# A change to a kernel

A Trainium2 kernel in Tile. Each change is traced through the code before it is run; then its result is given, and at the end why.

## The inputs

From the reference program:

~~~python
D_MODEL = 1024
BATCH = 1
SEQ = 1024
DEPTH = 1
DA_HEADS = 8
DA_HEAD_DIM = 64
DA_V_DIM = 2 * DA_HEAD_DIM
DA_QK_WIDTH = 2 * DA_HEADS * DA_HEAD_DIM
DA_WIDTH = DA_HEADS * DA_V_DIM
GLA_HEADS = 4
GLA_K_DIM = 128
GLA_V_DIM = 256
GLA_QK_WIDTH = GLA_HEADS * GLA_K_DIM
GLA_WIDTH = GLA_HEADS * GLA_V_DIM
GLA_GATE_RANK = 16
GLA_GATE_NORMALIZER = 16.0
GLA_CHUNK = 64
MIX_WIDTH = DA_WIDTH + GLA_WIDTH
Q_BLOCK = 128
NORM_EPS = 1e-6
IN_SPLITS = (DA_QK_WIDTH, DA_QK_WIDTH, DA_WIDTH, DA_WIDTH,
             GLA_QK_WIDTH, GLA_QK_WIDTH, GLA_WIDTH, GLA_WIDTH, GLA_GATE_RANK)
IN_WIDTH = sum(IN_SPLITS)
kernel_name = "hymba_diffattn_gla_sandwich"
_drawn_inputs = setup_inputs
def setup_inputs(seed: int = 0) -> dict:
    key = jax.random.key(seed)
    ks = jax.random.split(key, 14)
    f32 = jnp.float32
    L = DEPTH
    return {
        "x": jax.random.normal(ks[0], (BATCH, SEQ, D_MODEL), f32),
        "pre_norm_g": 1.0 + 0.02 * jax.random.normal(ks[1], (L, D_MODEL), f32),
        "post_norm_g": 1.0 + 0.02 * jax.random.normal(ks[2], (L, D_MODEL), f32),
        "w_in": jax.random.normal(ks[3], (L, D_MODEL, IN_WIDTH), f32) * D_MODEL ** -0.5,
        "w_gk_up": jax.random.normal(ks[4], (L, GLA_GATE_RANK, GLA_QK_WIDTH), f32) * GLA_GATE_RANK ** -0.5,
        "b_gk": 0.01 * jax.random.normal(ks[5], (L, GLA_QK_WIDTH), f32),
        "lambda_q1": 0.1 * jax.random.normal(ks[6], (L, DA_HEAD_DIM), f32),
        "lambda_k1": 0.1 * jax.random.normal(ks[7], (L, DA_HEAD_DIM), f32),
        "lambda_q2": 0.1 * jax.random.normal(ks[8], (L, DA_HEAD_DIM), f32),
        "lambda_k2": 0.1 * jax.random.normal(ks[9], (L, DA_HEAD_DIM), f32),
        "attn_subln_g": 1.0 + 0.02 * jax.random.normal(ks[10], (L, DA_V_DIM), f32),
        "gla_norm_g": 1.0 + 0.02 * jax.random.normal(ks[11], (L, GLA_V_DIM), f32),
        "w_out": jax.random.normal(ks[12], (L, MIX_WIDTH, D_MODEL), f32) * MIX_WIDTH ** -0.5,
    }
def setup_inputs(seed=0):
    import zlib
    import numpy as np
    out = dict(_drawn_inputs(seed))
    spreads = {}
    factors = {'post_norm_g': 3.944,
     'b_gk': 8.0,
     'lambda_q1': 4.685,
     'lambda_k2': 8.0,
     'attn_subln_g': 5.6,
     'gla_norm_g': 5.111}
    for name, (base, spread) in spreads.items():
        noise = np.random.default_rng([zlib.crc32(name.encode()), seed]).standard_normal(out[name].shape)
        drawn = base * np.exp(spread * noise) if base else spread * noise
        out[name] = __import__('jax').numpy.asarray(drawn.astype(out[name].dtype))
    for name, factor in factors.items():
        out[name] = (out[name] * factor).astype(out[name].dtype)
    return out
~~~

## The kernel

This version passes the check below. Parts that the changes do not touch are left out, as marked.

~~~python
from contextlib import ExitStack, nullcontext
import concourse.bass as bass
import concourse.tile as tile
from concourse import mybir
from concourse.masks import make_identity
from concourse._compat import with_exitstack
F32 = mybir.dt.float32
F32R = mybir.dt.float32r
AF = mybir.ActivationFunctionType
ALU = mybir.AluOpType
PSUM = bass.MemoryType.PSUM
P = 128
S = 1024
D = 1024
NT = S // P
KT = D // P
HB = 4
DA_HEADS = 8
GLA_HEADS = 4
EPS = 1e-6
BIG = 1e30
LAM_INIT = 0.2
QA, KA, VA, GA, QB, KB, VB, GB, GKL = 0, 1024, 2048, 3072, 4096, 4608, 5120, 6144, 7168
GK_RANK = 16
QSCALE = 128.0 ** -0.5
# ... lines 26 to 43 left out
):
    nc = tc.nc
    act, dve, pool, pe, sp = nc.scalar, nc.vector, nc.gpsimd, nc.tensor, nc.sync
    def fp(t):
        return t.bitcast(F32)
    def cols(half):
        return slice(half * 512, half * 512 + 512)
    const = ctx.enter_context(tc.tile_pool(name="const", bufs=1))
    pre_g = const.tile([P, KT], F32, name="pre_g")
    ident = const.tile([P, P], F32, name="ident")
    make_identity(nc, ident)
    eps_t = const.tile([P, 1], F32, name="eps_t")
    pool.memset(eps_t, EPS)
    ones = const.tile([P, P], F32R, name="ones")
    pool.memset(fp(ones), 1.0)
    NZ = 512
    maskt = const.tile([P, NZ + P], F32, name="maskt")
# ... lines 61 to 65 left out
    dsteps = [const.tile([P, NT], F32, name=f"dstep{g}") for g in range(GLA_HEADS)]
    bgk = const.tile([P, GLA_HEADS], F32, name="bgk")
    sub_g = const.tile([P, 1], F32, name="sub_g")
    gla_g = const.tile([P, 2], F32, name="gla_g")
    lam = const.tile([P, 1], F32, name="lam")
    lams = const.tile([P, 2], F32, name="lams")
# ... lines 72 to 81 left out
    mixe = tc.dram_tile([NT, 2, P, 8, P], F32, name="mixe")
    wod = [tc.dram_tile([2, P, D], F32, name=f"wo{e}_d") for e in range(2 * D // P)]
    yd = [[tc.dram_tile([P, 512], F32, name=f"y{st}{dh}_d") for dh in range(2)] for st in range(NT)]
    psum = ctx.enter_context(tc.tile_pool(name="psum", bufs=1, space=PSUM))
    def bank(i, shape, name):
        return psum.tile(shape, F32, tag=f"b{i}", name=name)
    free = list(range(8))
    def take_bank(shape, name):
        i = free.pop(0)
        return bank(i, shape, name), i
    def mm(*a, **k):
        tc.keep_in_program_order(pe.matmul(*a, **k))
    def tr(dst, src):
        tc.keep_in_program_order(pe.transpose(dst, src, ident))
    edge = ctx.enter_context(tc.tile_pool(name="edge", bufs=1, side="right"))
    pool.memset(edge.tile([P, 120], F32, name="edge"), 0.0)
    hw = ctx.enter_context(tc.tile_pool(name="hw", bufs=1, side="right", reuse_waits="tile"))
    hpool_cm = tc.tile_pool(name="hpool", bufs=1, side="right")
    hpool = hpool_cm.__enter__()
    H = {}
    def block(n):
        if n not in H:
            pool_h, pieces = (hpool, 1) if n in ("s3", "s4") else (hw, 2)
            H[n] = [
                [
                    pool_h.tile(
                        [P, HB // pieces, 512], F32R, tag=f"{n}_{part}{i}", name=f"{n}_{part}"
                    )
                    for i in range(pieces)
                ]
                for part in ("hi", "lo")
            ]
        return H[n]
    def at(part, j):
        per = HB // len(part)
        return part[j // per][:, j % per]
    for n in ("h11", "h12"):
        block(n)
    kp = ctx.enter_context(tc.tile_pool(name="kp", bufs=1))
    ap_cm = tc.tile_pool(name="ap", bufs=1)
    ap = ap_cm.__enter__()
    def t2k(tag, bufs, name, dt=F32, shape=(P, 512)):
        return ap.tile(list(shape), dt, tag=tag, name=name, bufs=bufs)
    def t_c(name, dt=F32):
        return t2k("c", 4, name, dt)
    def t_st(name, dt=F32):
        return t2k("st", 4, name, dt)
    pairs = [("VB", g, VB + 256 * g) for g in range(4)]
    pairs += [("KA", 0, KA), ("QB", 0, QB), ("KB", 0, KB), ("GB", 0, GB)]
    pairs += [("QB", 2, QB + 256), ("KB", 2, KB + 256)]
    pairs += [("GB", g, GB + 256 * g) for g in range(1, 4)]
    pairs += [("QA", 0, QA)]
    pairs += [(n, h, c + h * P) for h in (2, 4) for n, c in (("KA", KA), ("QA", QA))]
    pairs += [("GA", g, GA + g * P) for g in range(0, DA_HEADS, 2)]
    VALS = (len(pairs), len(pairs) + 1)
    pairs += [("VA", t, VA) for t in (0, 2)]
    pairs += [("KA", 6, KA + 768), ("QA", 6, QA + 768)]
    def wide(p):
        return pairs[p][0] == "VB"
    raws = {}
    def load_raw(p, halves=(0, 1)):
        if p >= len(pairs):
            return
        if p in VALS:
            return load_values("b11")
        c0 = pairs[p][2]
        for kh in halves:
            if kh not in raws.setdefault(p, {}):
                r = ap.tile([P, HB, 256], F32, tag="raw", name="w_raw", bufs=4)
                rows = slice(kh * 512, kh * 512 + 512)
                sp.dma_start(r, w_in[0, rows, c0 : c0 + 256].rearrange("(k p) c -> p k c", p=P))
                raws[p][kh] = r
    value_raws = {}
    def load_values(name):
        if name not in value_raws:
            c0 = VA + (name[2] == "2") * 512
            r0 = (name[1] == "2") * 512
            value_raws[name] = []
            for i, tag in enumerate({"b12": ("q0", "k0"), "b22": ("k1", "q1")}.get(name, ("raw",) * 2)):
                if tag == "raw":
                    r = ap.tile([P, 2, 512], F32, tag=tag, name="v_raw", bufs=4)
                else:
                    r = kp.tile([P, 2, 512], F32, tag=tag, name="v_raw")
                rows = slice(r0 + i * 256, r0 + i * 256 + 256)
                sp.dma_start(r, w_in[0, rows, c0 : c0 + 512].rearrange("(k p) c -> p k c", p=P))
                value_raws[name].append(r)
    EARLY = 5
    order = [(0, 1), (1, 1), (0, 2), (1, 2), (2, 1), (3, 1), (2, 2), (3, 2), (4, 1), (4, 2)]
    n_early = len(order)
    y, z = len(pairs) - 2, len(pairs) - 1
    groups = []
    for p in range(VALS[0]):
        if wide(p) and p % 2:
            groups[-1].append(p)
        else:
            groups.append([p])
    for prev, group in zip([[]] + groups, groups):
        for n in (1, 2, 5, 6, 4, 7):
            if (group[0], n) not in order[:n_early]:
                order += [(p, n) for p in group]
            if n == (7 - len(group) if group[0] < EARLY else 1 if group[0] == 10 else 2):
                order += [(p, 3) for p in prev]
    i = order.index((1, 4))
    order[i : i + 2] = order[i + 1], order[i]
    va, vb = VALS
    order += [(va, 1), (va - 1, 3), (vb, 1)] + [(p, n) for n in (2, 5, 6, 7, 4, 3) for p in VALS]
    order += [(y, 1), (y, 2), (y, 5), (z, 1), (z, 2), (z, 5), (y, 6), (z, 6), (y, 4)]
    order += [(y, 7), (z, 4), (z, 7), (y, 3), (z, 3)]
    LEAD = 8
    ws, ws_wide, early = {}, {}, {}
    def load_early(p):
        c0 = pairs[p][2]
        if wide(p):
            early[p] = [kp.tile([P, HB, 256], F32, tag=f"ks{i}", name="w_early") for i in range(2)]
        else:
            r = kp.tile([P, 2, HB, P], F32, tag="ks0", name="w_early")
            early[p] = [r[:, 0], r[:, 1]]
        for kh, r in enumerate(early[p]):
            rows = slice(kh * 512, kh * 512 + 512)
            n = 256 if wide(p) else P
            sp.dma_start(r, w_in[0, rows, c0 : c0 + n].rearrange("(k p) c -> p k c", p=P))
    def prepare(i):
        if i >= len(order) or i in ws:
            return
        if i < 4:
            act_ins, dve_ins = normed[0][:2]
            with tc.issue_after(act_ins.ins), tc.issue_after(dve_ins.ins):
                make_weights(i)
        else:
            make_weights(i)
    def fetch_raw(p, n, i):
        if not wide(p):
            load_raw(p)
            if i >= n_early:
                load_raw(p + 1)
        elif p == 0:
            load_raw(0)
            if n == 4:
                load_raw(2, (0,))
                load_raw(3, (0,))
            elif n == 7:
                load_raw(3, (1,))
        else:
            if n == 5:
                load_raw(2, (1,))
            elif n == 4:
                load_raw(4, (0,))
            elif n == 7:
                load_raw(4, (1,))
    def value_weights(n):
        for name in {1: ("b11", "b21"), 2: ("b12",), 5: ("b22",), 3: ()}.get(n, ()):
            load_values(name)
        if n in (7, 4):
            load_raw(y if n == 7 else z)
        b11, b12, b21, b22 = (value_raws.get(name) for name in ("b11", "b12", "b21", "b22"))
        src = {1: b11, 2: b21, 5: b11, 6: b11, 7: b12, 4: b21, 3: b22}[n]
        sums = {5: ((b11, b12),), 6: ((b11, b22), (b21, b21)), 7: ((b12, b22),)}.get(n, ())
        for dst, a in sums:
            for i in range(2):
                dve.tensor_tensor(dst[i], a[i], (b12 if n == 7 else b11)[i], ALU.subtract)
        his, los = [], []
        for i in range(2):
            his.append(ap.tile([P, 2, 512], F32R, tag="ring", name="w", bufs=NRING))
            act.copy(his[i], src[i])
        for i in range(2):
            los.append(ap.tile([P, 2, 512], F32R, tag="ring", name="w", bufs=NRING))
            dve.tensor_tensor(los[i], src[i], fp(his[i]), ALU.subtract)
        return his, los
    def make_weights(i):
        p, n = order[i]
        if (wide(p) and p % 2) or p == VALS[1]:
            ws[i] = ws_wide[p - 1, n]
            return
        if p in VALS:
            ws[i] = ws_wide[p, n] = value_weights(n)
            return
        if p in early and n < 3:
            src = early[p][n - 1]
        else:
            fetch_raw(p, n, i)
            if wide(p):
                (b11, b21), (b12, b22) = ([raws[q].get(kh) for kh in range(2)] for q in (p, p + 1))
            else:
                top, bot = raws[p][0], raws[p][1]
                b11, b12 = top[:, :, :P], top[:, :, P:]
                b21, b22 = bot[:, :, :P], bot[:, :, P:]
            def sub(dst, a, b):
                dve.tensor_tensor(dst, a, b, ALU.subtract)
                return dst
            if n == 5:
                src = sub(b11, b12, b11)
            elif n == 6:
                src = sub(b11, b22, b11)
            elif n == 4:
                src = sub(b21, b21, b11)
            elif n == 7:
                src = sub(b12, b22, b12)
            else:
                src = {1: b11, 2: b21, 3: b22}[n]
        if wide(p):
            w = [ap.tile([P, HB, 256], F32R, tag="ring", name="w", bufs=NRING) for _ in range(2)]
            ws_wide[p, n] = w
        else:
            w2 = ap.tile([P, 2, HB, P], F32R, tag="ring", name="w", bufs=NRING)
            w = [w2[:, 0], w2[:, 1]]
        act.copy(w[0], src)
        dve.tensor_tensor(w[1], src, fp(w[0]), ALU.subtract)
        ws[i] = w
    LEFT = {1: "h11", 2: "h12", 3: "s4", 4: "h22", 5: "s1", 6: "s2", 7: "s3"}
    NRING = 5
    def multiply(i, ps, start):
        p, n = order[i]
        hi, lo = H[LEFT[n]]
        w = ws.pop(i)
        if not wide(p):
            for j, (a, b) in enumerate(((0, hi), (1, hi), (0, lo))):
                for k in range(HB):
                    mm(
                        ps, w[a][:, k, :], at(b, k),
                        start=(start and j == 0 and k == 0), stop=(j == 2 and k == HB - 1),
                        skip_group_check=not start,
                    )
            return
        for j, (a, b) in enumerate(((0, hi), (1, hi), (0, lo))):
            for k in range(HB):
                for t in range(2):
                    c = (p % 2 * 2 + t) * P
                    mm(
                        ps[:, t * 256 : t * 256 + 256], at(b, k)[:, c : c + P], w[a][:, k, :],
                        start=(start and j == 0 and k == 0 and t == 0),
                        stop=(j == 2 and k == HB - 1), skip_group_check=True,
                    )
    def multiply_values(i, pss, start):
        p, n = order[i]
        hi, lo = H[LEFT[n]]
        w = ws.pop(i)
        for j, (a, b) in enumerate(((0, hi), (0, lo), (1, hi))):
            for k in range(HB):
                for u, ps in enumerate(pss):
                    c = ((p - VALS[0]) * 2 + u) * P
                    mm(
                        ps, at(b, k)[:, c : c + P], w[a][k // 2][:, k % 2, :],
                        start=(start and j == 0 and k == 0), stop=(j == 2 and k == HB - 1),
                        skip_group_check=True,
                    )
    decs = {}
    def take(kind, n, half, unit, c):
        cs = cols(half)
        if kind in ("QA", "KA"):
            h = n + unit
            ending = made[0] > len(order) - LEAD
            if ending and order[made[0] - 1][1] == 7:
                raw = ap.tile([P, 2, 512], F32R, tag="raw", name="qk_st", bufs=4)
                hi, lo = raw[:, 0], raw[:, 1]
            else:
                hi, lo = t_st("qk_hi", F32R), c.bitcast(F32R)
            scale = -0.125 if kind == "QA" else 1.0
            act.activation(hi, c, AF.Copy, scale=scale)
            dve.scalar_tensor_tensor(lo, c, scale, fp(hi), ALU.mult, ALU.subtract)
            d = qk_d["q" if kind == "QA" else "k"][h]
            for t, src in enumerate((hi, lo)):
                for m in range(2):
                    ins = sp.dma_start(d[m, t, :, cs], fp(src)[64 * m : 64 * m + 64])
                    if ending:
                        tc.keep_in_program_order(ins)
        elif kind in ("GA", "GB"):
            g = t_st("g")
            act.activation(g, c, AF.Exp, scale=-1.0)
            act.activation(g, g, AF.Ln, bias=1.0)
            act.activation(g, g, AF.Exp, scale=-1.0)
            dve.tensor_tensor(c, c, g, ALU.mult)
            d = g_d[n + unit] if kind == "GA" else gg_d[n][unit]
            sp.dma_start(d[:, cs], c)
        elif kind == "QB":
            g = n + unit
            e_q, _ = decs[g]
            qd = t_st("gqd")
            dve.scalar_tensor_tensor(c, c, QSCALE, e_q[:, cs], ALU.mult, ALU.mult)
            dve.tensor_tensor(
                qd.rearrange("p (n i) -> p n i", i=P),
                c.rearrange("p (n i) -> p n i", i=P),
                dsteps[g][:, half * 4 : half * 4 + 4].unsqueeze(2).to_broadcast([P, 4, P]),
                ALU.mult,
            )
            for t, src in enumerate((c, qd)):
                sp.dma_start(gq_d[g][t, :, cs], src)
        else:
            g = n + unit
            dve.tensor_tensor(c, c, decs[g][1][:, cs], ALU.mult)
            sp.dma_start(gq_d[g][2, :, cs], c)
    def take_values(p, half, unit, p0, p1):
        n = pairs[p - p % 2][1]
        tiles = slice(half * 4 + p % 2 * 2, half * 4 + p % 2 * 2 + 2)
        p0, p1 = (t.rearrange("p (n u c) -> p u n c", u=2, c=P) for t in (p0, p1))
        st = t_st("gv_st").rearrange("p (u n c) -> p u n c", u=2, c=P)
        dve.tensor_tensor(st, p0, p1, ALU.add)
        for u in range(2):
            sp.dma_start(gv_d[n + unit][u, :, tiles, :], st[:, u])
    def take_heads(tile, unit, p0, p1):
        c, hi = t_c("c"), t_st("v_hi", F32R)
        lo = c.bitcast(F32R)
        dve.tensor_tensor(c, p0, p1, ALU.add)
        act.copy(hi, c)
        dve.tensor_tensor(lo, c, fp(hi), ALU.subtract)
        for t, src in enumerate((hi, lo)):
            sp.dma_start(
                v_d[unit][:, t, :, tile, :].rearrange("u p c -> p u c"),
                fp(src).rearrange("p (u c) -> p u c", c=P),
            )
    sums = {}
    def step_values(i):
# ... lines 393 to 395 left out
        if n in (1, 2, 5, 4):
            for b in state:
                b[name], b["i" + name] = take_bank([P, 512], name)
        multiply_values(i, [b[name] for b in state], n not in (6, 7, 3))
        if n == 7:
            s3 = kp.tile([P, 2, 512], F32, tag="ks1" if p == VALS[0] else "ks0", name="s3")
# ... lines 402 to 417 left out
    def step(i):
# ... lines 419 to 422 left out
        def snap(k, ps):
            other = k == "s3" and (wide(p) or p >= len(pairs) - 2)
            b[k] = t_c("s") if other else t2k("s", 4, "s")
            act.copy(b[k], ps)
# ... lines 427 to 430 left out
        ps = b[name]
        multiply(i, ps, n not in (6, 7, 3))
        def done(half, unit, p0, p1):
            if wide(p):
                return take_values(p, half, unit, p0, p1)
            c = t_c("c")
            dve.tensor_tensor(c, p0, p1, ALU.add)
            take(kind, m, half, unit, c)
# ... lines 439 to 455 left out
    def t_dec(name):
        dec_n[0] += 1
        return kp.tile([P, S], F32, tag=("k0", "k1", "q0", "q1")[dec_n[0] % 4], name=name)
    xs, x2 = [], []
    def load_x(st):
        if st < 4:
            if st % 2 == 0:
                tag = ("s3_hi0", "s3_lo0")[st // 2]
                x2.append(hpool.tile([P, 2, D], F32, tag=tag, name="x2"))
            xt = x2[-1][:, st % 2, :]
        else:
            xt = t_dec("xt")
        sp.dma_start(xt, x[0, st * P : (st + 1) * P, :])
        xs.append(xt)
    def scale_x(st, cs, engine=pool):
        x_cs = xs[st][:, cs]
        return engine.tensor_scalar(x_cs, x_cs, norms[st], 1.0, ALU.mult, ALU.mult)
    norms, normed = {}, []
    def norm_x(*sts):
        n = len(sts)
        ssq = const.tile([P, 4, n], F32, tag=f"ssq{sts[0]}", name="ssq", bufs=1)
        for i, st in enumerate(sts):
            junk = hw.tile([P, D], F32, tag=("s2_hi0", "s2_lo0")[st % 2], name="junk")
# ... lines 479 to 504 left out
    def put(ps, k, dst, j):
        hi, lo = dst
        act.activation(at(hi, j), ps, AF.Copy, scale=pre_g[:, k : k + 1])
        dve.scalar_tensor_tensor(
            at(lo, j), ps, pre_g[:, k : k + 1], fp(at(hi, j)), ALU.mult, ALU.subtract
        )
    f1 = [hpool.tile([P, HB, 512], F32, tag=f"s4_{n}0", name=f"f1{n}") for n in ("hi", "lo")]
# ... lines 512 to 525 left out
    def parts(n, j, f):
        hi, lo = block(n)
        act.copy(at(hi, j), f)
        dve.tensor_tensor(at(lo, j), f, fp(at(hi, j)), ALU.subtract)
# ... lines 530 to 553 left out
    def wo_step(n):
        if n in (1, 6) and wo_open:
# ... lines 556 to 560 left out
            else:
                los = [
                    (slice(c, c + 256), ap.tile([P, 256], F32R, tag="gu", name="wo_lo", bufs=5))
# ... lines 564 to 570 left out
        if n in (1, 6) and wo_todo and not wo_open:
            e, dh = wo_todo.pop(0)
            raw = ap.tile([P, 512], F32, tag="t4", name="wo_raw", bufs=1)
# ... lines 574 to 579 left out
    def go(n):
        for _ in range(n):
            i = made[0]
            if i == len(order):
                return
            made[0] = i + 1
            for a in range(4):
                prepare(i + a)
            step(i)
            if order[i][0] >= EARLY and order[i][0] not in VALS:
                wo_step(order[i][1])
            for _ in range(2 if order[i][0] in VALS else 1):
                if fill and next(fill[0], 0) == 0:
                    fill.pop(0)
    prepare(0)
    first(0)
    for i in range(1, 4):
        prepare(i)
    go(1)
    first(1)
    go(2)
    norm_x(4, 5)
    norm_x(6, 7)
    go(1)
    for j in range(HB):
        blocks(j)
        go(1)
    go(2)
    s4 = [kp.tile([P, 2, 512], F32, tag=f"k{i}", name="s4") for i in range(2)]
    for j in range(HB):
        dve.tensor_tensor(s4[j // 2][:, j % 2], f1[1][:, j], f1[0][:, j], ALU.subtract)
    for j in range(HB):
        parts("s4", j, s4[j // 2][:, j % 2])
    gkl = kp.tile([P, S], F32R, tag="ks0", name="gkl")
    ku = kp.tile([P, 2, 512], F32R, tag="ks1", name="ku")
    up, keep = ku[:, 0], fp(ku)[:, 1]
    def low_rank():
        R = GK_RANK
        pool.memset(keep, 1.0)
        pool.memset(keep.rearrange("p (c i) -> p c i", i=64)[:, :, 0:1], 0.0)
        gk_up = t_c("gk_up")[:R]
        sp.dma_start(gk_up, w_gk_up[0])
        wl2 = kp.tile([P, KT + HB, 64], F32R, tag="q0", name="wl2")
        wd = t_c("wd").rearrange("p (k r) -> p k r", r=R)
        wd, wl = wd[:, KT : KT + HB], wd[:, :KT]
        sp.dma_start(wl, w_in[0, :, GKL : GKL + GK_RANK].rearrange("(k p) c -> p k c", p=P))
        pool.memset(fp(wl2), 0.0)
        dve.tensor_tensor(wd, wl[:, HB:], wl[:, :HB], ALU.subtract)
        for dst, src in ((wl2[:, :KT], wl), (wl2[:, KT:], wd)):
            dve.tensor_copy(dst[:, :, :R], src)
            dve.tensor_tensor(dst[:, :, 32 : 32 + R], src, fp(dst[:, :, :R]), ALU.subtract)
        pool.memset(fp(gkl), 0.0)
        pool.memset(fp(up), 0.0)
        dve.tensor_copy(up[0:R], gk_up)
        dve.tensor_copy(up[32 : 32 + R], gk_up)
        dve.tensor_tensor(up[64 : 64 + R], gk_up, fp(up[0:R]), ALU.subtract)
        dve.tensor_tensor(up[96 : 96 + R], gk_up, fp(up[0:R]), ALU.subtract)
        go(2)
        for half in range(2):
            cs = cols(half)
            ps, i = take_bank([P, 512], "gkl_ps")
            terms = ((0, "h11"), (HB, "h12")) if half == 0 else ((0, "s1"), (KT, "h22"))
            for part in range(2):
                for o, n in terms:
                    for k in range(HB):
                        mm(
                            ps[:64], wl2[:, o + k, :], at(H[n][part], k),
                            start=(part == 0 and o == 0 and k == 0),
                            stop=(part == 1 and o != 0 and k == HB - 1),
                        )
            free.append(i)
            low = t_c("low")[:R]
            act.copy(low, ps[32 : 32 + R])
            dve.tensor_tensor(low, low, ps[:R], ALU.add)
            dve.tensor_copy(gkl[0:R, cs], low)
            dve.tensor_copy(gkl[64 : 64 + R, cs], low)
            dve.tensor_tensor(gkl[32 : 32 + R, cs], low, fp(gkl[0:R, cs]), ALU.subtract)
            dve.tensor_tensor(gkl[96 : 96 + R, cs], low, fp(gkl[0:R, cs]), ALU.subtract)
            go(1)
    def decay(g):
        b, t = t_dec("b"), t_dec("t")
        for half in range(2):
            cs = cols(half)
            ps, i = take_bank([P, 512], "gk")
            mm(ps, up[:, g * P : (g + 1) * P], gkl[:, cs], start=True, stop=True)
            act.activation(t[:, cs], ps, AF.Abs, bias=bgk[:, g : g + 1])
            dve.tensor_scalar(b[:, cs], ps, bgk[:, g : g + 1], 0.0, ALU.add, ALU.min)
            free.append(i)
        act.activation(t, t, AF.Exp, scale=-1.0)
        act.activation(t, t, AF.Ln, bias=1.0)
        dve.tensor_tensor(t, b, t, ALU.subtract)
        for half in range(2):
            cs = cols(half)
            dve.tensor_tensor_scan(b[:, cs], keep, t[:, cs], 0.0, ALU.mult, ALU.add)
        b4 = b.rearrange("p (n c i) -> p n c i", c=2, i=64)
        dstep = dsteps[g]
        last = const.tile([P, NT, 2], F32, tag="last", name="last", bufs=2)
        dve.tensor_copy(last, b4[:, :, :, 63])
        dve.tensor_tensor(
            b4[:, :, 0, :], b4[:, :, 0, :],
            last[:, :, 0:1].to_broadcast([P, NT, 64]), ALU.subtract,
        )
        dve.tensor_copy(dstep[:, 0:1], last[:, 0, 0:1])
        dve.tensor_tensor(dstep[:, 1:], last[:, 1:, 0], last[:, :-1, 1], ALU.add)
        act.activation(dstep, dstep, AF.Exp, scale=1.0 / 16)
        act.activation(t, b, AF.Exp, scale=-1.0 / 16)
        act.activation(b, b, AF.Exp, scale=1.0 / 16)
        decs[g] = b, t
    go(6)
    sp.dma_start(bgk, b_gk[0].rearrange("(t p) -> p t", p=P))
    low_rank()
    go(9)
    decay(0)
    go(7)
    decay(1)
    sp.dma_start(sub_g, attn_subln_g[0].rearrange("(p o) -> p o", o=1))
    dve.tensor_scalar(sub_g, sub_g, 1.0 - LAM_INIT, None, ALU.mult)
    sp.dma_start(gla_g, gla_norm_g[0].rearrange("(t p) -> p t", p=P))
    lam4 = t_c("lam4").rearrange("p (a b) -> p a b", b=128)[:, :, :64]
    for i, src in enumerate((lambda_q1, lambda_k1, lambda_q2, lambda_k2)):
        sp.dma_start(lam4[:, i, :], src[0:1, :].to_broadcast([P, 64]))
    for i in range(2):
        dve.tensor_tensor(lam4[:, 2 * i, :], lam4[:, 2 * i, :], lam4[:, 2 * i + 1, :], ALU.mult)
        dve.tensor_reduce(lams[:, i : i + 1], lam4[:, 2 * i, :], mybir.AxisListType.X, ALU.add)
    act.activation(lams, lams, AF.Exp)
    dve.tensor_tensor(lam, lams[:, 0:1], lams[:, 1:2], ALU.subtract)
    dve.tensor_scalar(lam, lam, LAM_INIT, None, ALU.add)
    go(order.index((6, 3)) + 1 - made[0])
    decay(2)
    go(4)
    decay(3)
    loaded = {}
    def gla_loads(g, half):
        if g < GLA_HEADS and (g, half) not in loaded:
            cs = cols(half)
            kq = kp.tile([P, 2, 512], F32, tag="q0", name="kq")
            v = kp.tile([P, 2, 4, P], F32, tag="k0", name="gv")
            if not spare:
                spare.append(kp.tile([P, 2, 512], F32, tag="q1", name="gqd"))
            qd = spare[0][:, 0]
            sp.dma_start(kq[:, 0], gq_d[g][2, :, cs])
            sp.dma_start(kq[:, 1], gq_d[g][0, :, cs])
            for t in range(2):
                sp.dma_start(v[:, t], gv_d[g][t, :, half * 4 : half * 4 + 4, :])
            sp.dma_start(qd, gq_d[g][1, :, cs])
            loaded[g, half] = kq, v, qd
        return loaded.get((g, half))
    def gla(g):
        u = None
        for half in range(2):
            cs = cols(half)
            kq, v, qd = gla_loads(g, half)
            gates = kp.tile([P, 2, 512], F32, tag="ks1", name="gg")
            yield
            o = kp.tile([P, 2, 512], F32, tag="ks0", name="go")
            an = kp.tile([P, 2, 4, P], F32, tag="k1", name="gan")
            a, kn = an[:, 0], an[:, 1]
            pa, ib = take_bank([P, 4, P], "pa")
            for i in range(4):
                c = slice(i * P, i * P + P)
                mm(pa[:, i, :], kq[:, 0, c], kq[:, 1, c], start=True, stop=True)
            free.append(ib)
            act.copy(a, pa)
            pool.affine_select(
                a, a, [[0, 4], [1, P]], ALU.is_ge, 0.0, base=0, channel_multiplier=-1
            )
            pk, ib = take_bank([P, 4, P], "pk")
            for i in range(4):
                tr(pk[:, i, :], kq[:, 0, i * P : i * P + P])
            free.append(ib)
            act.copy(kn, pk)
            for t in range(2):
                sp.dma_start(gates[:, t], gg_d[g][t, :, cs])
            yield
            yield
            yield
            us = [u]
            for m in range(2):
                kv, ib = take_bank([P, 2, 256], "kv")
                n = half * 4 + 2 * m
                for i in range(min(2, NT - 1 - n)):
                    mm(
                        kv[:, i].rearrange("p (t c) -> p t c", c=P), kn[:, 2 * m + i, :],
                        v[:, :, 2 * m + i, :], start=True, stop=True,
                    )
                for i in range(min(2, NT - 1 - n)):
                    u1, u = u, ap.tile([P, 256], F32, tag="gu", name="gu", bufs=5)
                    if u1 is None:
                        dve.tensor_copy(u, kv[:, i])
                    else:
                        dve.scalar_tensor_tensor(
                            u, u1, dsteps[g][:, n + i : n + i + 1], kv[:, i], ALU.mult, ALU.add
                        )
                    us.append(u)
                free.append(ib)
            yield
            yield
            for m in range(2):
                po, ib = take_bank([P, 2, 256], "gpo")
                for i in range(2):
                    c = slice((2 * m + i) * P, (2 * m + i + 1) * P)
                    for t in range(2):
                        oc = po[:, t, i * P : (i + 1) * P]
                        mm(
                            oc, v[:, t, 2 * m + i, :], a[:, 2 * m + i, :],
                            start=True, stop=(us[2 * m + i] is None),
                        )
                        if us[2 * m + i] is not None:
                            u_t = us[2 * m + i][:, t * P : (t + 1) * P]
                            mm(oc, u_t, qd[:, c], start=False, stop=True)
                act.copy(o[:, :, m * 256 : m * 256 + 256], po)
                free.append(ib)
            yield
            gla_loads(*((g, 1) if half == 0 else (g + 1, 0)))
            sqs = kp.tile([P, 2, 512], F32, tag="k1", name="sqs")
            for t in range(2):
                act.activation(sqs[:, t], o[:, t], AF.Square)
            sq = t_c("sq")
            dve.tensor_tensor(sq, sqs[:, 0], sqs[:, 1], ALU.add)
            hl = kp.tile([P, 2, 512], F32R, tag="k1", name="sq_hl")
            act.copy(hl[:, 0], sq)
            dve.tensor_tensor(hl[:, 1], sq, fp(hl[:, 0]), ALU.subtract)
            yield
            yield
            yield
            ms, ib = take_bank([P, 512], "gms")
            for i in range(2):
                mm(ms, ones, hl[:, i], start=(i == 0), stop=(i == 1))
            r = t_c("r")
            act.activation(r, ms, AF.Ln, bias=eps_t, scale=1.0 / 256)
            free.append(ib)
            act.activation(r, r, AF.Exp, scale=-0.5)
            m_hi = gates.bitcast(F32R)
            for t in range(2):
                dve.scalar_tensor_tensor(
                    o[:, t], o[:, t], gla_g[:, t : t + 1], r, ALU.mult, ALU.mult
                )
                dve.tensor_tensor(o[:, t], o[:, t], gates[:, t], ALU.mult)
                act.copy(m_hi[:, t], o[:, t])
                m_lo = o[:, t].bitcast(F32R)
                dve.tensor_tensor(m_lo, o[:, t], fp(m_hi[:, t]), ALU.subtract)
                for i, src in enumerate((m_hi[:, t], m_lo)):
                    sp.dma_start(
                        mixe[half * 4 : half * 4 + 4, i, :, 2 * g + t, :].rearrange("s p c -> p s c"),
                        fp(src).rearrange("p (s c) -> p s c", c=P),
                    )
            yield
    def chain(*streams):
        for st in streams:
            yield from st
    def load_qk(h, n, half):
        if h % 2 and half == 0 and n != "q":
            t = smps[0].tile([P, 2, 512], F32R, tag=f"{n}0", name=f"{n}0")
        else:
            t = kp.tile([P, 2, 512], F32R, tag=f"{n}{half}", name=f"{n}{half}")
        for m in range(2):
            d = qk_d["q" if n == "q" else "k"][h][m, :, :, cols(half)]
            if n != "ks":
                ins = sp.dma_start(fp(t[:, m]), d.rearrange("t p s -> (t p) s"))
            else:
                for i in range(2):
                    ins = sp.dma_start(fp(t[64 * i : 64 * i + 64, m]), d[1 - i])
        qk_load[:] = [ins.ins]
        qk[h, n, half] = t
    qk, smps, qk_load = {}, [], []
    go(order.index((9, 3)) + 1 - made[0])
    fill.append(chain(*(gla(g) for g in range(GLA_HEADS))))
    go(len(order) - made[0] - LEAD)
    for _ in fill[0] if fill else ():
        pass
    fill.clear()
    for n in ("q", "k", "ks"):
        load_qk(0, n, 1)
        if n != "q":
            load_qk(0, n, 0)
    load_qk(0, "q", 0)
    E, wo = D // P, {}
    md = mixd.rearrange("(e p) s -> p e s", p=P)
    def weights(e):
        i = e % 8
        wo[e] = [
            hw.tile(
                [P, D], F32R, tag=f"{('h11', 'h12', 's1', 'h22')[i // 2]}_{n}{i % 2}", name=f"wo_{n}"
            )
            for n in ("hi", "lo")
        ]
        engine = sp if e < E else pool
        for t in range(2):
            ins = engine.dma_start(fp(wo[e][t]), wod[e][t])
            if e >= E:
                tc.keep_in_program_order(ins)
    n_mix = [0]
    def mix_tiles():
        n_mix[0] += 1
        return [
            hw.tile([P, 8, P], F32R, tag=f"s2_{n}{n_mix[0] % 2}", name=f"m_{n}")
            for n in ("hi", "lo")
        ]
    def mix(st):
        part = mix_tiles()
        for t in range(2):
            ins = sp.dma_start(fp(part[t]), mixe[st, t])
            if st < 2:
                tc.keep_in_program_order(ins)
        return part
# ... lines 885 to 891 left out
    go(3)
    assert not wo_todo and not wo_open
    ap_cm.__exit__(None, None, None)
    hpool_cm.__exit__(None, None, None)
    order_b = list(free)
    assert len(order_b) == 8
    SC, TR, PO, Y = order_b[:3], order_b[3:5], order_b[5], order_b[6:]
    def merge(*streams):
        now = [st[0] for st in streams]
        live = [iter(st[3]) for st in streams]
        until = [None] * len(streams)
        while any(live):
            ready = [i for i, it in enumerate(live) if it and (until[i] is None or until[i]())]
            i = min(ready, key=lambda i: now[i])
            now[i] = max(now[i], min(now[k] for k in ready))
# ... lines 907 to 915 left out
    smp_cm = tc.tile_pool(name="sm", bufs=1, reuse_waits="tile")
    smp = smp_cm.__enter__()
    smps.append(smp)
    pp = ctx.enter_context(tc.tile_pool(name="pp", bufs=1, side="right", reuse_waits="tile"))
    stored, last_mix = [], {}
    def pin(first, ins):
        if first:
            tc.keep_in_program_order(ins)
    def parts_of(n):
        return [(0, n)] if n <= 512 else [(0, 512), (512, n)]
    def load_v(h):
        v = [smp.tile([P, NT, P], F32R, tag="v", name=f"v{t}", bufs=4) for t in range(2)]
        for t in range(2):
            with tc.issue_after(qk_load[0]) if h else nullcontext():
                ins = sp.dma_start(fp(v[t]), v_d[h // 4][h % 4, t])
            if h == 0:
                tc.keep_in_program_order(ins)
        return v
    v_first = load_v(0)
    n_sc, n_tr = [0], [0]
    def sc_bank(name, shape):
        n_sc[0] += 1
        return bank(SC[n_sc[0] % 3], shape, name)
    def tr_bank(name, shape):
        n_tr[0] += 1
        return bank(TR[n_tr[0] % 2], shape, name)
    w, used, scored, opened = {}, set(), [], {}
    def scores(h, qb):
        n = (qb + 1) * P
        qc = slice(qb % 4 * P, qb % 4 * P + P)
        st = const.tile([P, 6], F32, tag="stt", name="stt", bufs=4)
        p0 = pp.tile([P, n], F32, tag=f"p0_{qb}", name="p0", bufs=1 + (qb > 5))
        p1 = smp.tile([P, S], F32, tag="p1", name="p1", bufs=2)
        for m, p in enumerate((p0, p1)):
            q = qk[h, "q", qb // 4][:, m, qc]
            parts = parts_of(n)
            if h == DA_HEADS - 1 and (qb, m) in ((1, 1), (0, 0), (0, 1)):
                parts = [(0, 512)]
            for i, (a, b) in enumerate(parts):
# ... lines 955 to 977 left out
                if last:
# ... lines 979 to 981 left out
                    )
                if last and m:
                    dve.reciprocal(st[:, 4:6], st[:, 2:4])
                    pool.tensor_scalar(
# ... lines 986 to 994 left out
    def all_scores():
        for h in range(DA_HEADS):
            for qb in range(NT - 1, -1, -1):
                if qb in (3, 5) and h:
                    yield lambda h=h, half=qb // 4: (h - 1, half) in used
                yield from scores(h, qb)
                if qb == 4 and h + 1 < DA_HEADS:
                    for n in ("q", "k", "ks"):
                        load_qk(h + 1, n, 1)
# ... lines 1004 to 1009 left out
    def blocks_of(kt, half):
        return range(max(kt - 4 * half, 0), 4)
    def turn(h, half, kts):
        pt = tr_bank("wtr", [P, 512])
        n = 0
        for kt in kts:
            for i in blocks_of(kt, half):
                tr(pt[:, n : n + P], w[h, 4 * half + i][:, kt * P : (kt + 1) * P])
                n += P
        hi = smp.tile([P, 512], F32R, tag="wt_hi", name="wt_hi", bufs=3)
        lo = smp.tile([P, 512], F32R, tag="wt_lo", name="wt_lo", bufs=3)
        act.copy(hi[:, :n], pt[:, :n])
        dve.tensor_tensor(lo[:, :n], pt[:, :n], fp(hi[:, :n]), ALU.subtract)
        return hi, lo
    def weigh(po, half, kts, v, wt):
        hi, lo = wt
        n = 0
        for kt in kts:
            ns = len(blocks_of(kt, half)) * P
            for i, (a, b) in enumerate(((v[0], hi), (v[1], hi), (v[0], lo))):
                mm(
                    po[:, 512 - ns :], a[:, kt, :], b[:, n : n + ns],
                    start=(kt == 0 and i == 0), stop=(kt >= 4 * half and i == 2),
                    skip_group_check=True,
                )
            n += ns
    def attn_norm(h, half, o):
        if h < DA_HEADS - 1:
            gate = smp.tile([P, 512], F32, tag="gate", name="gate", bufs=2)
        else:
            gate = kp.tile([P, 512], F32, tag=("q1", "k1")[half], name="gate")
        with tc.issue_after(qk_load[0]):
            sp.dma_start(gate, g_d[h][:, cols(half)])
        sq = smp.tile([P, 512], F32, tag="r", name="sq", bufs=1)
        hl = smp.tile([P, 512], F32R, tag="sq_hl", name="sq_hl", bufs=1)
        fold = smp.tile([P, 512], F32, tag="fold", name="fold", bufs=1)
# ... lines 1046 to 1056 left out
        mm(ms, ones, hl, start=True, stop=True)
        if h == DA_HEADS - 1 and not half:
            opened[TR[n_tr[0] % 2]] = None
        r = smp.tile([P, 512], F32, tag="r", name="r", bufs=1)
# ... lines 1061 to 1071 left out
    def all_values():
        AHEAD = 2
# ... lines 1074 to 1079 left out
        def norm_step():
            while norms_todo:
                c = next(norms_todo[0], None)
                if c is not None:
                    return
                norms_todo.pop(0)
        for i, (h, half, kts) in enumerate(units):
# ... lines 1087 to 1097 left out
            if kts == (0,):
                o = smp.tile([P, 512], F32, tag="o", name="o", bufs=3)
# ... lines 1100 to 1102 left out
            if last:
                act.copy(o, po)
                if half and h + 1 < DA_HEADS:
                    vs[h + 1] = load_v(h + 1)
                norms_todo.append(attn_norm(h, half, o))
# ... lines 1108 to 1118 left out
    wop = ctx.enter_context(tc.tile_pool(name="wop", bufs=1, side="right", reuse_waits="tile"))
    mix_load = []
    def load_mix(st, e, n, pool_d=None):
        rows = slice(st * P, (st + 1) * P)
        if pool_d:
            raw = pool_d.tile([P, 4, P], F32, tag="m_raw", name="m_raw", bufs=4)
        else:
            raw = wop.tile([P, 4, P], F32, tag="m_raw", name="m_raw", bufs=4)
        mix_load[:] = [sp.dma_start(raw[:, :n, :], md[:, e : e + n, rows]).ins]
        return raw
    def mix_part(st, e, n, raw=None, pool_d=None):
        raw = load_mix(st, e, n, pool_d) if raw is None else raw
        if pool_d:
            hi, lo = (
                pool_d.tile([P, 4, P], F32R, tag=f"m_{p}", name=f"m_{p}", bufs=4) for p in ("hi", "lo")
            )
        else:
            hi, lo = mix_tiles()
        pin(pool_d, act.copy(hi[:, :n, :], raw[:, :n, :]))
        dve.tensor_tensor(lo[:, :n, :], raw[:, :n, :], fp(hi[:, :n, :]), ALU.subtract)
        return hi, lo
    def last_part(st, part):
        src = last_mix[st // 4][:, st % 4 * P : st % 4 * P + P]
        hi, lo = part
        pin(True, act.copy(hi[:, 3, :], src))
        dve.tensor_tensor(lo[:, 3, :], src, fp(hi[:, 3, :]), ALU.subtract)
    def times(ps, part, e0, dh, e, last):
        mh, ml = part
        hi, lo = wo[e]
        for i, (a, b) in enumerate(((mh, hi), (ml, hi), (mh, lo))):
            mm(
                ps, a[:, e - e0, :], b[:, cols(dh)],
                start=(e == e0 and i == 0), stop=(e == last and i == 2),
            )
    def y_bank(st, dh, name):
        return bank(Y[dh], [P, 512], name)
    def y_tile(ps):
        y = smp.tile([P, 512], F32, tag="yst", name="yst", bufs=2)
        act.copy(y, ps)
        return y
# ... lines 1159 to 1228 left out
    def sums_of(n):
        if n not in sums_so_far:
            yp = sums_so_far[n] = kp.tile([P, 2, 512], F32, tag=("k0", "ks0", "q0")[n], name="yp")
            for dh in range(2):
                sp.dma_start(yp[:, dh], yd[ENDS[n]][dh])
        return sums_so_far[n]
    def mix_pair(n):
        hi, lo = (t.rearrange("p (a b) c -> p a b c", b=4) for t in mix_tiles())
        for i, st in enumerate(ENDS[n : n + 2]):
            raw = load_mix(st, 4, 3)
            act.copy(hi[:, i, :3], raw[:, :3])
            dve.tensor_tensor(lo[:, i, :3], raw[:, :3], fp(hi[:, i, :3]), ALU.subtract)
            parts_d[st] = hi[:, i], lo[:, i]
    def early_ends():
        for e in range(4, 7):
            last_times(ENDS[2], 0, parts_d[ENDS[2]], e)
        for st in ENDS[:2]:
            last_part(st, parts_d[st])
            for dh in range(2):
                last_times(st, dh, parts_d[st], 7)
        seed(ENDS[2], 1, PO, sums_of(2)[:, 1])
        for st in ENDS[2:4]:
            last_part(st, parts_d[st])
    parts_d, ps_d = {}, {}
    opened.update(dict.fromkeys(Y))
    LAST, ENDS = 2, [4, 5, 6, 7, 0, 1, 2, 3]
    def open_bank(b):
        if b not in opened:
            opened[b] = bank(b, [P, 512], "yps")
            mm(opened[b], ones, wo[4][0][:, :512], start=True, stop=True)
    def seed(st, dh, b, yp):
        open_bank(b)
        ps = ps_d[st, dh] = opened.pop(b, None) or bank(b, [P, 512], "yps")
        opened[b] = None
        pin(b not in Y, act.copy(ps, yp))
    def last_times(st, dh, part, e):
        mh, ml = part
        hi, lo = wo[e]
        for i, (a, b) in enumerate(((mh, hi), (ml, hi), (mh, lo))):
            mm(
                ps_d[st, dh], a[:, e - 4, :], b[:, cols(dh)],
                start=False, stop=(e == 7 and i == 2), skip_group_check=True,
            )
    T = 8 * 36.0
    LAG, SOON = 34.0, 2.0
# ... lines 1274 to 1283 left out
    fin = ctx.enter_context(tc.tile_pool(name="fin", bufs=3, reuse_waits="tile"))
    post_g = fin.tile([P, D], F32, name="post_g", bufs=1)
# ... lines 1286 to 1288 left out
    def fetch(n):
# ... lines 1290 to 1294 left out
        if n > 2:
            yps[n] = [fin.tile([P, 512], F32, name="yp", bufs=6) for _ in range(2)]
            for dh in range(2):
                sp.dma_start(yps[n][dh], yd[st][dh])
        if n >= NT - LAST:
            xts[n] = fin.tile([P, D], F32, name="xt", bufs=2)
            sp.dma_start(xts[n], x[0, st * P : st * P + P, :])
    def prime(n):
        if n < 3 or n >= NT:
            return
        st = ENDS[n]
        if n > 3:
            parts_d[st] = mix_part(st, 4, 3, raws_d[n], fin)
            last_part(st, parts_d[st])
        for dh in range(2):
            seed(st, dh, banks[(2 * n + dh) % 8], yps[n][dh])
    def finish(n):
        st = ENDS[n]
        rows = slice(st * P, (st + 1) * P)
        y = fin.tile([P, D], F32, name="y")
        ssq = const.tile([P, 4, 1], F32, tag="end_ssq", name="ssq", bufs=3)
        for dh in range(2):
            for e in range((8, 8, 7 - 3 * dh)[n] if n < 3 else 4, 8):
                last_times(st, dh, parts_d[st], e)
            junk = fin.tile([P, 512], F32, name="junk", bufs=2)
            pin(True, act.activation(
                junk, ps_d[st, dh], AF.Square, scale=D**-0.5, accum_out=ssq[:, 2 + dh]
            ))
            if not dh:
                dve.tensor_scalar(ssq[:, 0], ssq[:, 2], EPS, None, ALU.add)
                if n >= NT - LAST:
# ... lines 1326 to 1352 left out
    half = pin(nc.vector.tensor_scalar(t[:, 2], s, eps, -0.5, ALU.add, ALU.mult))
# ... lines 1354 to 1364 left out
_INS = [
# ... lines 1366 to 1368 left out
_TC = {"schedule_with_timeline_sim": True}
_OUTS = [((1, 1024, 1024), "float32")]
def kernel(**inputs):
# ... lines 1372 to 1378 left out
    for name in _INS:
        a = _np.ascontiguousarray(inputs[name])
        arrays[f"in_{name}_dram"] = a
        args.append(nc.dram_tensor(f"in_{name}_dram", a.shape, _mybir.dt.from_np(a.dtype), kind="ExternalInput").ap())
    for i, (shape, dtype) in enumerate(_OUTS):
        dt = _mybir.dt.from_np(_np.dtype(dtype))
        args.append(nc.dram_tensor(f"out_{i}_dram", shape, dt, kind="ExternalOutput").ap())
# ... lines 1386 to 1391 left out
~~~

## The check

Each version is built for the chip and then run in the instruction-level simulator with its race detector on. The run must end, and the outputs must be finite and agree with the reference within bounds. A version can fail by a data race, a semaphore race, a deadlock, NaN or inf, wrong values, a read of memory that it has not written, or a refusal by the build. The simulator fills memory that was never written with NaN and refuses most reads of bytes that still belong to an earlier tile. Tile gives a tile its slot at its first write; tiles of one tag take their slots in the order in which the code first writes them, while other ready work may be reordered; a deadlock over slots is found when the kernel is built.

## Change 1, to the kernel above

~~~diff
--- before.py
+++ after.py
@@ -731,6 +731,9 @@
             kq, v, qd = gla_loads(g, half)
             gates = kp.tile([P, 2, 512], F32, tag="ks1", name="gg")
             yield
+            if not g and not half:
+                yield
+                yield
             o = kp.tile([P, 2, 512], F32, tag="ks0", name="go")
             an = kp.tile([P, 2, 4, P], F32, tag="k1", name="gan")
             a, kn = an[:, 0], an[:, 1]
~~~

### Trace

1. The single hunk adds two bare `yield`s in `gla(g)`, after the first `yield`, for `g == 0`, `half == 0` only. No instruction, shape or semaphore is added. It shifts every later GLA instruction two `next(fill[0], 0)` calls against the projection steps in `go`. That touches the order on the `free` bank list, ap tag "c", and kp tags q0, k0, q1, k1, ks0, ks1, which the value steps also use.

2. Count of yields per half: 1 + 3 + 2 + 1 + 3 + 1 = 11. Eight halves give 88. The change makes 90.

3. Pair indices: VB 0-3; KA0 4, QB0 5, KB0 6, GB0 7, QB2 8, KB2 9, GB1-3 10-12, QA0 13, KA2/QA2/KA4/QA4 14-17, GA 18-21, VALS = (22, 23), y = 24, z = 25. `len(order)` = 26 × 7 = 182, `LEAD` = 8.

4. Position of the fill start. For p ≥ 5 each group lists (p,1), (p,2), (p-1,3), (p,5), (p,6), (p,4), (p,7); group 10 places (9,3) right after (10,1). Fill is appended after (9,3). Steps until VALS: group 10 has 5 left, (10,2), (10,5), (10,6), (10,4), (10,7). Groups 11-21 give 77. Total 82, one `next` each. Then (22,1) gives calls 83-84, (21,3) gives 85, (23,1) gives 86-87, (22,2) gives 88-89, (23,2) gives 90-91.

5. End of GLA. Before: call 88 writes the last normalisation segment, after step (22,2). After: call 90, after step (23,2). The last half's segments by call: start 78→80, o/an 79→81, kv 82→84, po 84→86, sqs/hl 85→87, ms 88→90.

6. Question: do the kp tags collide with `load_values`? `prepare(i + a)` runs three steps ahead. With index A = (22,1), A+1 = (21,3), A+2 = (23,1), A+3 = (22,2), A+4 = (23,2), A+5 = (22,5), A+6 = (23,5), A+7 = (22,6). After step A-1 call 82 has run.
- `prepare(A+3)` runs at the start of step A: `value_weights(2)` loads "b12" into tags q0, k0. This comes after call 82.
- `prepare(A+5)` runs at the start of step A+2, after call 85: `value_weights(5)` loads "b22" into k1, q1.

7. Old timing: b12's tiles are traced after call 82 (kv segment, reading `v` in k0). The po segment at call 84 still reads `v[:, t, ...]` afterwards. The DMA into k0 waits for `v`'s release, so for po. Step A+1's weights do not need b12, and b12 is first read in `prepare(A+5)`, after call 85. b22 in k1 follows `hl` (call 85), whose last read is ms at call 88, after step A+3. b22 is first read at n = 6, `prepare(A+7)`, at step A+4. PE order holds: ms precedes the matmuls that need b22.

8. New timing, tag k1. `an` is written at call 81, and its last read is po at call 86. b22[0] is traced at the start of A+2, before call 86. `sqs` and `hl` come at call 87. First-write order on k1, one buffer: an, b22[0], sqs, hl. So `sqs` waits for b22[0]'s release. b22 is read by `sums` at n = 6 and 7, and as `src` at n = 3, `act.copy(his[i], src[i])`, in `prepare(A+13)`.

9. Does that wait close a cycle? `mm(ms, ones, hl[:, i])` is at call 90, after step A+4. `mm` keeps program order on PE, so all matmuls from A+5 on follow ms. ms needs hl, which needs sqs, which needs b22[0] released, which needs the n = 3 copies into "ring" tiles. The ring has `NRING = 5` slots and each `value_weights` takes 4. The n = 3 tiles need slots held by n = 4 weights (A+11, A+12), and those are released only by matmuls of those steps. Those matmuls sit behind ms. The cycle is closed: ms → hl → sqs → b22[0] release → n = 3 ring slot → matmuls A+11 → ms.

10. Tag k0, new timing. `v` is last read at po, call 86, after step A+2. b12's DMA waits for it. `prepare(A+5)` reads b12 into weights for A+5, which follow po on PE, so k0 forms no cycle. On q1, b22[1] waits for `spare`, last read at po; that resolves the same way.

11. Banks. Value steps take two banks per (p, n); the body of `step_values` is partly left out, so `free` cannot be counted. An empty list would raise at tracing. The GLA takes at calls 84, 86, 90 meet at most the banks of (22,1), (23,1), (22,2), (23,2) plus leftovers of pair 21; at call 90 that may reach eight, if n = 1 banks stay held and n = 2 opens new ones.

12. Weighing. The k1 cycle of step 9 follows from printed lines and holds on every schedule; the build should find it. An empty `free` at call 90 is possible and would come earlier, at tracing, but rests on unseen lines. Forecast: deadlock over slots.

Verdict before the run: it deadlocks (chance of passing: 7 in 100).

### Result

The version deadlocked.

~~~text
DeadlockException: Deadlock detected!
Tile wo_hi_5925 (needed by I-5927, InstDMACopy from kernel.py::871) is waiting for a slot of tag 'h11_hi0' of pool 'hw' (bufs=1); all of that tag's slots are held by h11_hi_171.
Tile q0_5922 (needed by I-5923, InstDMACopy from kernel.py::841) is waiting for a slot of tag 'q0' (without tag= or offset=, a tile's tag is its name) of pool 'kp' (bufs=1); all of that tag's slots are held by v_raw_5136.
Tile w_raw_5417 (needed by I-5418, InstDMACopy from kernel.py::152) is waiting for a slot of tag 'raw' of pool 'ap' (bufs=4); all of that tag's slots are held by v_raw_4814, v_raw_4816, v_raw_5046, v_raw_5048.
Tile sqs_5273 (needed by I-5274, InstActivation from kernel.py::799) is waiting for a slot of tag 'k1' of pool 'kp' (bufs=1); all of that tag's slots are held by v_raw_5209.
Tile q1_5903 (needed by I-5904, InstDMACopy from kernel.py::841) is waiting for a slot of tag 'q1' (without tag= or offset=, a tile's tag is its name) of pool 'kp' (bufs=1); all of that tag's slots are held by v_raw_5211.
Tile k0_5909 (needed by I-5910, InstDMACopy from kernel.py::841) is waiting for a slot of tag 'k0' (without tag= or offset=, a tile's tag is its name) of pool 'kp' (bufs=1); all of that tag's slots are held by v_raw_5138.
Tile w_5327 (needed by I-5328, InstTensorCopy from kernel.py::245) is waiting for a slot of tag 'ring' of pool 'ap' (bufs=5); all of that tag's slots are held by w_5215, w_5217, w_5219, w_5221, w_5325.
If the tiles on a line above must be live at the same time, raise bufs= for their tag or give some of them another tag.
  line 1389, in kernel: with _tile.TileContext(nc, **_TC) as tc:
~~~

## Trying a fix

Step 9 found this cycle: `sqs_5273` waits in `k1` behind `v_raw_5209`. The message shows it biting sooner, likely at (22,5): `w_5215` to `w_5221` and `w_5325` fill the ring, so `w_5327` waits. The repair must absorb two calls before the value steps.

~~~diff
--- before.py
+++ after.py
@@ -755,6 +755,7 @@
                 sp.dma_start(gates[:, t], gg_d[g][t, :, cs])
             yield
-            yield
-            yield
+            if g or half:
+                yield
+                yield
             us = [u]
             for m in range(2):
~~~

The first half keeps its two added yields and drops two of the three before `us = [u]`, so from `kv` on every segment returns to its old call: sqs and hl at 85, ms at 88, before b22 is loaded. Only the first `pa` and `pk` segment moves two calls, from 2 to 4. That rotates the `free` list differently for some steps; both banks are returned at once, so the count holds and the risk is small. Chance of passing: 90 in 100.

The patched version passed the check.

The run confirms the cure; the patched version was not run on a chip. The change now delays only the first `pa`/`pk` segment, giving up two yields of gap before `kv`. "must absorb two calls before the value steps" is too strict: "b22" is first read at n = 6, so by the printed lines loading it there, after `sqs` and `hl` at call 87, is another place to mend. "likely at (22,5)" names the step whose four tiles, `w_5215` to `w_5221`, hold the ring; `w_5325` and the waiting `w_5327` belong to (22,6). "before b22 is loaded" fits `sqs` and `hl` at 85, but not `ms` at 88.

## Why change 1 failed

The rule comes from the check's description: tiles of one tag are first written in code order, and `k1` has one buffer in pool `kp`. Before the change, the last GLA half wrote `sqs` and `hl` at call 85, just before `prepare` of (22,5) loads "b22". They therefore stood ahead of b22[0], and `ms` waited for no value tile in `k1`.

On a chip. The build stops while the instructions are being ordered, so no program exists and nothing reaches a chip.

The trace in hindsight. Steps 8 and 9 decided it. Step 8 holds, with the `k1` order an (call 81), b22[0] (after 85), sqs and hl (87). The counts of steps 2 and 4 hold too: 11 yields per half, 88 before the change and 90 after it, and 82 calls before (22,1).

Step 9 closed the cycle at its last link, the n = 3 tiles behind the n = 4 weights. The ring stalls earlier, at the n = 6 tiles behind the n = 5 weights, with the same dependence on `ms`.

One phrase of step 11 is too wide: it says that value steps take two banks per (p, n), but the printed line takes banks only for `n in (1, 2, 5, 4)`. The step also rested on the left-out lines of `step_values`. The result settles it: the failing version was traced to the end and stopped in scheduling, so `free` did not run empty.

To carry over. When a change shifts one interleaved instruction stream against another, redo the first-write order of every tag the two share, with its number of buffers. Then check whether a tile now queued behind a long-lived holder feeds, directly or through other waits, work that must run before that holder can be released. Here that work is a matmul kept in program order.
